# A change to a kernel

A Trainium2 kernel in raw Bass. Each change is traced through the code before it is run; then its result is given, and at the end why.

## The inputs

From the reference program:

~~~python
D_MODEL = 1024
BATCH = 1
SEQ = 256
DEPTH = 2
D_MIX = D_MODEL
D_FF = 2816
NORM_EPS = 1e-6
CONV_W = 4
A_WIDTH = 384
A_HEADS = 6
A_HEAD_DIM = A_WIDTH // A_HEADS
LRU_C = 8.0
B_WIDTH = 384
B_HEADS = 6
B_HEAD_DIM = B_WIDTH // B_HEADS
B_GROUPS = 2
B_STATE = 128
B_CHUNK = 128
B_CONV_DIM = B_WIDTH + 2 * B_GROUPS * B_STATE
B_IN = B_WIDTH + B_CONV_DIM + B_HEADS
C_WIDTH = 256
C_GROUPS = 4
C_GROUP_DIM = C_WIDTH // C_GROUPS
C_CHUNK = 128
IN_COLS = 2 * A_WIDTH + B_IN + 2 * C_WIDTH
RET_HEADS = 4
RET_QK_DIM = 128
RET_V_DIM = 128
RET_CHUNK = 128
MLA_HEADS = 8
MLA_NOPE = 64
MLA_ROPE = 32
MLA_V = 64
Q_LORA = 256
KV_LORA = 128
Q_BLOCK = 128
ROPE_THETA = 10000.0
EPS = 1e-6
RET_Q_W = RET_HEADS * RET_QK_DIM
RET_V_W = RET_HEADS * RET_V_DIM
IN_SPLITS = [RET_Q_W, RET_Q_W, RET_V_W, RET_V_W, Q_LORA, KV_LORA, MLA_ROPE]
IN_WIDTH = sum(IN_SPLITS)
IN_OFFSETS = list(np.cumsum(IN_SPLITS)[:-1])
MIX_WIDTH = RET_HEADS * RET_V_DIM + MLA_HEADS * MLA_V
def setup_inputs(seed=0):
    out = dict(first_inputs(seed))
    for name, value in second_inputs(seed + 1).items():
        if name != "x":
            out[name + "_2"] = value
    return out
def setup_inputs(seed=0):
    import zlib
    import numpy as np
    out = dict(_drawn_inputs(seed))
    spreads = {}
    factors = {'lru_b_r': 8.0,
     'lru_b_i': 8.0,
     'sgu_ln_g': 3.407,
     'sgu_ln_b': 8.0,
     'ffn1_norm_2': 8.0,
     'mix_norm_2': 4.255,
     'ret_head_norm_2': 8.0,
     'q_lat_norm_2': 8.0,
     'kv_lat_norm_2': 8.0,
     'qn_nope_2': 8.0,
     'qn_rope_2': 8.0,
     'kn_nope_2': 8.0,
     'kn_rope_2': 8.0,
     'ffn2_norm_2': 8.0}
    for name, (base, spread) in spreads.items():
        noise = np.random.default_rng([zlib.crc32(name.encode()), seed]).standard_normal(out[name].shape)
        drawn = base * np.exp(spread * noise) if base else spread * noise
        out[name] = __import__('jax').numpy.asarray(drawn.astype(out[name].dtype))
    for name, factor in factors.items():
        out[name] = (out[name] * factor).astype(out[name].dtype)
    return out
~~~

## The kernel

This version passes the check below. Parts that the changes do not touch are left out, as marked.

~~~python
import numpy as np
import concourse.bass as bass
import concourse.mybir as mybir
from concourse.alu_op_type import AluOpType as ALU
F32 = mybir.dt.float32
F32R = mybir.dt.float32r
I32 = mybir.dt.int32
ACT = mybir.ActivationFunctionType
AX = mybir.AxisListType
P = 128
T = 256
D = 1024
# ... lines 13 to 25 left out
STAGES = [("ffn", 0), ("mix1", 0), ("ffn", 1), ("ffn", 2), ("mix1", 1), ("ffn", 3),
          ("ffn", 4), ("mix2", 0), ("ffn", 5), ("ffn", 6), ("mix2", 1), ("ffn", 7)]
FFN_STAGE = [e for e, (k, _) in enumerate(STAGES) if k == "ffn"]
AFTER = ["mix1", "post", "mix1", "post", "mix2", "plain", "mix2", "end"]
LAST = CHUNKS - 1
# ... lines 31 to 35 left out
ADD_SCALE = {7: 0.5, 8: 1.0, 9: 0.5, 10: 0.5, 11: 1.0, 12: 0.5}
# ... lines 37 to 43 left out
def down_unit(e, j, i):
    return FIRST_UNIT[e] + 6 * j + 4 + i + (4 if j < LAST else 0)
# ... lines 46 to 67 left out
def turned_at(m, e, t, n):
    lo, hi = pieces(e, t)[n]
    bank = m.tr[t] if lo == 2 else m.acc[t][lo // 4]
# ... lines 71 to 82 left out
    at, out = 0, {}
# ... lines 84 to 102 left out
        at, n = CONST[name]
# ... lines 104 to 124 left out
    def up(self):
        self.raised += 1
        return self.sem, 1
    def at(self, n):
        return self.sem, n
class Steps:
    def __init__(self, nc, name, table, first):
        self.sem, self.name, self.table, self.first, self.raised = (
            nc.alloc_semaphore(name), name, table, first, 0)
# ... lines 134 to 137 left out
    def at(self, step, turn):
        return self.sem, 1 if self.first else self.table[self.name, step, turn]
class Signals:
    def __init__(self, nc, table, first):
# ... lines 142 to 156 left out
        self.stored = nc.alloc_semaphore("out_stored")
# ... lines 158 to 168 left out
        self.last_low = [Signal(nc, f"last_hidden_low_{t}") for t in two]
        self.acc_done = [Signal(nc, f"acc_done_{t}") for t in two]
# ... lines 171 to 174 left out
        self.x_ready = [Signal(nc, f"x_ready_{t}") for t in two]
# ... lines 176 to 184 left out
        self.vec = Steps(nc, "mixer_vector", table, first)
# ... lines 186 to 191 left out
class Memory:
    def __init__(self, nc):
# ... lines 194 to 202 left out
        self.gpre = self.C("gpre").rearrange("p (e k) -> p e k", e=len(STAGES))
# ... lines 204 to 210 left out
        self.cols = 15856
        self.scratch = sb("scratch", [P, self.cols])
        self.place = 0
        bank = [nc.alloc_psum_tensor(f"ps_{n}", [P, 512], F32)
                for n in ("acc00", "acc01", "acc10", "acc11", "gu0", "gu1", "tr0", "tr1")]
        self.acc = [[bank[0], bank[1]], [bank[2], bank[3]]]
        self.gu, self.tr = bank[4:6], bank[6:8]
# ... lines 218 to 221 left out
        self.hh = self.fr[:, 0:1024].rearrange("p (t n) -> p t n", t=4)
        self.hl = self.fr[:, 1024:2048].rearrange("p (t n) -> p t n", t=4)
# ... lines 224 to 231 left out
    def carve(self, at, *shape):
        n = int(np.prod(shape))
        assert at + n <= self.cols, (at, shape)
        a = self.scratch[:, at:at + n]
        self.place = at + n
# ... lines 237 to 241 left out
    def then(self, *shape):
        return self.carve(self.place, *shape)
    def C(self, name):
        at, n = CONST[name]
        return self.const[:, at:at + n]
    def p1(self, name):
        at, n = P1[name]
        return self.params[:, at:at + n]
    def p2(self, name):
        at, n = P2[name]
        return self.params[:, at:at + n]
class Mixer1:
    def __init__(self, m):
# ... lines 255 to 261 left out
        self.row = m.carve(m.place, D)
        self.conv = m.carve(m.place - D, 10, T)
# ... lines 264 to 272 left out
        self.sp = m.then(5, 15)
# ... lines 274 to 283 left out
class Mixer2:
    def __init__(self, m):
        self.gg = m.carve(0, 2, 512)
        self.turn = m.carve(0, 2, 512)
        at = m.place
# ... lines 289 to 295 left out
        q_at = m.place
        self.q, self.k = m.then(2, 768), m.then(2, 768)
        self.v = m.then(2, 512)
        qt_at = m.place
        self.row = m.carve(qt_at, D)
        self.q_t = m.carve(qt_at, 8, T)
        kt_at = m.place
        self.k_t = m.then(8, T)
        end = m.place
# ... lines 305 to 307 left out
        self.small = m.carve(m.cols - 240, 240)
        def cut(at, n):
            return self.small[:, at:at + n]
        assert end <= m.cols - 240, end
# ... lines 312 to 321 left out
        self.kr = m.carve(m.cols - 240 + 174, 2, 32)
        self.cT_h = m.fr[:, 0:768].rearrange("p (k t) -> p k t", k=3)
        self.cT_l = m.fr[:, 768:1536].rearrange("p (k t) -> p k t", k=3)
def tok(t):
    return slice(t * P, (t + 1) * P)
# ... lines 327 to 330 left out
def hidden_place(j, t):
    return 2 * (j % 2) + t
def both_places(j):
    return slice(2 * (j % 2), 2 * (j % 2) + 2)
# ... lines 335 to 343 left out
def load_first(engine, m, aps, k, half, landed):
    cols = slice(512 * k + 256 * half, 512 * k + 256 * half + 256)
    engine.dma_start(m.unit(0)[:, cols], aps["stream"][0, :, cols]).then_inc(landed, 16)
def tensor_program(nc, m, s, m1, m2):
    pe = nc.tensor
    ident = m.C("ident")
    def split_weights(u, lo, n):
        slot = u % RING
        return m.wh[:, slot, lo:lo + n], m.wl[:, slot, lo:lo + n]
    def product(out, xh, xl, weights, start, stop):
        wh, wl = weights
        pe.matmul(out, xh, wh, start=start, stop=False)
        pe.matmul(out, xh, wl, start=False, stop=False)
        return pe.matmul(out, xl, wh, start=False, stop=stop)
# ... lines 358 to 360 left out
    def turn_x(e, t, n):
        kind = STAGES[e][0]
        lo, hi = pieces(e, t)[n]
        if kind != "ffn":
            pe.wait_ge(*s.xn_ready[t].at(normed_count(e, t, n)))
        elif e:
            pe.wait_ge(*s.x_ready[t].at(2 * (e - 1) + lo // 4 + 1))
# ... lines 368 to 370 left out
        for k in range(lo, hi):
            p = pe.transpose(turned_at(m, e, t, n)[:, (k - lo) * P:(k - lo + 1) * P], source[:, t, k * P:(k + 1) * P], ident)
        p.then_inc(*s.x_turned[t].up())
    def gate_up(f, j, t, q):
        e = FFN_STAGE[f]
# ... lines 376 to 382 left out
        for kk in range(2):
            k = 2 * q + kk
            p = product(m.gu[t][:, :], m.xh[:, k, tok(t)], m.xl[:, k, tok(t)],
                        split_weights(u, 512 * kk, 512), k == 0, k == KD - 1)
# ... lines 387 to 392 left out
    def turn_last(f, t):
        pe.wait_ge(*s.hid_done[t].at(11 * f + LAST + 1))
        for i in range(2):
            p = pe.transpose(m.tr[t][:, i * P:(i + 1) * P], m.hid[:, t, i * P:(i + 1) * P], ident)
        p.then_inc(*s.turned[t].up())
    def down(f, j, t, half):
        place = hidden_place(j, t)
        if j < LAST:
            pe.wait_ge(*s.both_low.at(squared_count(f, j)))
        else:
            pe.wait_ge(*s.last_low[t].at(f + 1))
        for i in range(2):
            u = down_unit(FFN_STAGE[f], j, i)
            if half == 0 and (t == 0 or j in (0, LAST)):
                pe.wait_ge(*s.low_done.at(u + 1))
            p = product(m.acc[t][half][:, :], m.hh[:, place, tok(i)], m.hl[:, place, tok(i)],
                        split_weights(u, 512 * half, 512), j == 0 and i == 0, j == LAST and i == 1)
            if j == LAST and i == 1:
                p.then_inc(*s.acc_done[t].up())
# ... lines 412 to 417 stand in the diff
            pe.wait_ge(*s.x_split[t].at(piece_count(e, t, piece_of(e, t, q))))
        pe.wait_ge(*s.low_done.at(u + 1))
        for kk in range(2):
            k = 2 * q + kk
            p = product(out[:, 0:width], m.xh[:, k, tok(t)], m.xl[:, k, tok(t)],
                        split_weights(u, kk * width, width), k == 0, k == KD - 1)
        if q == 3:
            p.then_inc(*s.pe.done(*step))
            if t == 1:
                s.freed[u] = s.pe.at(*step)
        elif t == 1:
            release(p, u, s.unit_free)
    def out_part(e, t, u, n, xh, xl):
        if t == 0:
            pe.wait_ge(*s.low_done.at(u + 1))
        for half in range(2):
            p = product(m.acc[t][half][:, :], xh, xl, split_weights(u, 512 * half, 512), n == 0,
                        n == KD - 1)
            if n == KD - 1:
                p.then_inc(*s.acc_done[t].up())
                s.freed[u] = s.acc_done[t].at(s.acc_done[t].raised)
        if t == 1 and n < KD - 1:
            release(p, u, s.unit_free)
    def wake(n):
        pe.wait_ge(*s.setup.at(1))
        one = m.minus_half[:, 0:1]
        pe.matmul(m.tr[1][:, 0:n], one.broadcast_to([P, P]), one.broadcast_to([P, n]), start=True, stop=True)
    used = []
    def kind(t, k, of_x, of_weights):
        return pe.matmul(m.gu[t][:, :], of_x[:, k, tok(t)], of_weights[:, k // 2, 512 * (k % 2):512 * (k % 2) + 512],
# ... lines 448 to 500 left out
    def units(f, j, t, lo, hi):
        for q in range(lo, hi):
            gate_up(f, j, t, q)
    def steady(f):
        for j in range(1, LAST):
            for t in range(2):
                units(f, j, t, 0, 4)
            for t in range(2):
                down(f, j - 1, t, 0)
                down(f, j - 1, t, 1)
    def last_of_first(f):
        units(f, LAST, 0, 0, 4)
        units(f, LAST, 1, 0, 1)
        down(f, LAST - 1, 0, 0)
        turn_last(f, 0)
        down(f, LAST - 1, 0, 1)
        down(f, LAST, 0, 0)
        down(f, LAST, 0, 1)
        units(f, LAST, 1, 1, 4)
    def post(f, e):
        last_of_first(f)
        down(f, LAST - 1, 1, 0)
        down(f, LAST - 1, 1, 1)
# ... lines 524 to 527 left out
        down(f, LAST, 1, 0)
        down(f, LAST, 1, 1)
# ... lines 530 to 534 left out
    def plain(f, e):
        last_of_first(f)
        down(f, LAST - 1, 1, 0)
        turn_last(f, 1)
        down(f, LAST - 1, 1, 1)
        turn_x(e, 0, 0)
        turn_x(e, 0, 1)
        down(f, LAST, 1, 0)
        down(f, LAST, 1, 1)
        units(f + 1, 0, 0, 0, 2)
        turn_x(e, 1, 0)
        turn_x(e, 1, 1)
        units(f + 1, 0, 0, 2, 4)
        units(f + 1, 0, 1, 0, 4)
    def end(f, e):
        last_of_first(f)
        down(f, LAST - 1, 1, 0)
# ... lines 552 to 558 stand in the diff
        vu, tiles, out = zdt + 4, zdt + 8, zdt + 21
        done, A, V, G = s.pe.done, s.act, s.vec, s.pool
        conv = m1.conv
        def tile(n, out):
            u = tiles + n
            pe.wait_ge(*s.low_done.at(u + 1))
            wh, wl = split_weights(u, 0, 1024)
            for k in range(KD):
                w = slice(k * P, (k + 1) * P)
                pe.matmul(out, wh[:, w], m.xh[:, k, :], start=k == 0, stop=False)
                pe.matmul(out, wh[:, w], m.xl[:, k, :], start=False, stop=False)
                p = pe.matmul(out, wl[:, w], m.xh[:, k, :], start=False, stop=k == KD - 1)
            p.then_inc(*done(f"tile{n}", l))
# ... lines 572 to 576 left out
        def spatial():
# ... lines 578 to 582 left out
            out = m.tr[0].rearrange("p (t n) -> p t n", t=2)
# ... lines 584 to 587 left out
        def turn_spatial():
            for t in range(2):
                pe.wait_ge(*V.at(f"sg{t}", l))
            for j in range(2):
                for t in range(2):
                    p = pe.transpose(m.tr[1][:, j * T + t * P:j * T + (t + 1) * P], m1.sg[:, t, j * P:(j + 1) * P],
# ... lines 594 to 618 left out
        def chunk_scores():
            pe.wait_ge(*A.at("silu bc", l))
            pe.wait_ge(*V.at("sg low", l))
            for g in range(2):
                for c in range(2):
                    pe.matmul(m.tr[0][:, (2 * g + c) * P:(2 * g + c + 1) * P], conv[:, 3 + g, tok(c)],
                              conv[:, 5 + g, tok(c)], start=True, stop=True)
            for g in range(2):
                p = pe.transpose(m.tr[1][:, tok(g)], conv[:, 3 + g, 0:P], ident)
            p.then_inc(*done("cb", l))
        def turn_inputs(t):
            pe.wait_ge(*A.at("silu x", l))
            turn_three(lambda j: conv[:, 7 + j, tok(t)], m.gu[t], f"x turned{t}")
        def chunk_state():
            pe.wait_ge(*G.at("xdec", l))
            pe.wait_ge(*A.at("b_tok", l))
            for g in range(2):
                p = pe.matmul(m.tr[1][:, 192 * g:192 * g + 192], m1.b_tok[:, tok(g)],
                              m1.xdec[:, 192 * g:192 * g + 192], start=True, stop=True)
            p.then_inc(*done("state", l))
        def chunk_outputs(t):
# ... lines 640 to 642 left out
            for h in range(6):
                p = pe.matmul(m.gu[t][:, 64 * h:64 * h + 64], m1.diff[:, h, tok(t)],
                              m1.xdt[:, t, 64 * h:64 * h + 64], start=True, stop=True)
            p.then_inc(*done(f"y{t}", l))
        def from_state():
            pe.wait_ge(*A.at("state", l))
            pe.wait_ge(*V.at("cb", l))
            for g in range(2):
                p = pe.matmul(m.tr[0][:, 192 * g:192 * g + 192], conv[:, 5 + g, P:T],
                              m1.state[:, 192 * g:192 * g + 192], start=True, stop=True)
            p.then_inc(*done("y_off", l))
        def turn_normed(t):
            pe.wait_ge(*V.at(f"yn{t}", l))
            turn_three(lambda j: m1.y[:, t, j * P:(j + 1) * P], (m.tr[1], m.gu[0])[t], f"yn turned{t}")
        def zdt_part(t, q):
            part(e, t, zdt, q, ZDT_W, m.gu[t], True, (f"zdt{t}", l))
        def vu_part(t, q):
            part(e, t, vu, q, 512, m.tr[t], False, (f"vu{t}", l))
# ... lines 661 to 666 left out
        def output(t, n):
# ... lines 668 to 675 left out
            if k < 3:
                out_part(e, t, out + n, n, m.xh[:, k, tok(t)], m.xl[:, k, tok(t)])
            else:
                out_part(e, t, out + n, n, m1.mix_h[:, k - 3, tok(t)], m1.mix_l[:, k - 3, tok(t)])
        pe.wait_ge(s.const_loaded, 16)
        last_of_first(f)
        down(f, LAST - 1, 1, 0)
        down(f, LAST - 1, 1, 1)
# ... lines 684 to 687 left out
        down(f, LAST, 1, 0)
        down(f, LAST, 1, 1)
# ... lines 690 to 756 left out
    def mix2(f, e):
# ... lines 758 to 779 left out
        def turn_latent(t):
            pe.wait_ge(*V.at(f"lat{t}", turn))
            for j in range(3):
                p = pe.transpose(m.tr[t][:, j * P:(j + 1) * P], m2.lat[:, t, j * P:(j + 1) * P], ident)
            p.then_inc(*done(f"lat turned{t}", turn))
        def up_queries(t, i):
# ... lines 786 to 791 left out
            xh, xl = m2.cT_h[:, i, tok(t)], m2.cT_l[:, i, tok(t)]
            product(m.acc[0][0][:, :], xh, xl, split_weights(uq + i, 0, 512), i == 0, i == 1)
            p = product(m.acc[0][1][:, 0:256], xh, xl, split_weights(uq + i, 512, 256), i == 0, i == 1)
# ... lines 795 to 800 left out
        def up_keys(t):
# ... lines 802 to 805 left out
            xh, xl = m2.cT_h[:, 2, tok(t)], m2.cT_l[:, 2, tok(t)]
            product(m.acc[1][0][:, :], xh, xl, split_weights(uq + 2, 0, 512), True, True)
            p = product(m.acc[1][1][:, :], xh, xl, split_weights(uq + 2, 512, 512), True, True)
# ... lines 809 to 1026 left out
def scalar_program(nc, m, s, m1, m2, aps):
# ... lines 1028 to 1030 left out
    def split(n):
        for _ in range(n):
            u = at_unit[0]
            if u == UNITS:
                return
            act.wait_ge(*s.loaded(u))
            if u >= RING:
                act.wait_ge(*s.freed[u - RING])
            if gains[u]:
                e, k = gains[u]
                go(m.wh[:, u % RING, 0:512], m.unit(u)[:, 0:512], ACT.Copy, scale=m.gpre[:, e, k:k + 1])
                a = go(m.wh[:, u % RING, 512:1024], m.unit(u)[:, 512:1024], ACT.Copy,
                       scale=m.gpre[:, e, k + 1:k + 2])
            else:
                a = go(m.wh[:, u % RING, 0:widths[u]], m.unit(u)[:, 0:widths[u]], ACT.Copy)
            a.then_inc(*s.high_done.up())
            at_unit[0] += 1
# ... lines 1048 to 1051 left out
    def post_squares(e, t, half):
        scale = 1 / 16 if HALF_STEP[e] else 1 / 32
        act.wait_ge(*s.acc_done[t].at(2 * (e - 1) + half + 1))
        go(m.mg[:, t, 512 * half:512 * half + 512], m.acc[t][half][:, :], ACT.Square, scale=scale,
           accum_out=m.pss[:, t, half:half + 1]).then_inc(*s.post_squared[t].up())
    def x_squares(e, t, half):
        if e:
            act.wait_ge(*s.x_ready[t].at(2 * (e - 1) + half + 1))
# ... lines 1060 to 1062 left out
        go(m.mg[:, t, 512 * half:512 * half + 512], m.x[:, t, 512 * half:512 * half + 512], ACT.Square,
           scale=1 / 32, accum_out=m.xss[:, t, half:half + 1]).then_inc(*s.x_squared[t].up())
    def x_high(e, t, n):
        lo, hi = pieces(e, t)[n]
        act.wait_ge(*s.x_turned[t].at(piece_count(e, t, n)))
        go(m.xh[:, lo:hi, tok(t)], by_head(turned_at(m, e, t, n), hi - lo), ACT.Copy).then_inc(
            *s.x_high[t].up())
    def silu(f, j, t):
        act.wait_ge(*s.gu_done[t].at(11 * f + j + 1))
        if j == 0:
            act.wait_ge(*s.x_rms[t].at(FFN_STAGE[f] + 1))
        go(m.s[:, t, :], m.gu[t][:, 0:CW], ACT.Silu, scale=m.xr[:, t:t + 1]).then_inc(*s.silu_done[t].up())
    def last_high(f, t):
        act.wait_ge(*s.turned[t].at(f + 1))
        go(m.hh[:, hidden_place(LAST, t), :], m.tr[t][:, 0:CW], ACT.Copy).then_inc(*s.last_high[t].up())
    def both_high(f, j):
        act.wait_ge(*s.squared.at(squared_count(f, j)))
        go(m.hh[:, both_places(j), :], m.hid_t, ACT.Copy).then_inc(*s.both_high.up())
    def load_gain(e):
        if e:
            act.wait_ge(*s.x_ready[1].at(2 * e))
        act.dma_start(m.gpost[:, :], aps["post_gains"][e]).then_inc(s.post_gain_loaded, 16)
    def load_params(e):
        kind, l = STAGES[e]
        name, n = ("params1", P1_COLS) if kind == "mix1" else ("params2", P2_COLS)
        act.dma_start(m.params[:, 0:n], aps[name][l]).then_inc(s.params_loaded, 16)
    def load_row(e):
        mixer = m1 if STAGES[e][0] == "mix1" else m2
        act.dma_start(mixer.row, aps["gain_rows"][mixer_turn(e)]).then_inc(s.row_loaded, 16)
# ... lines 1092 to 1116 left out
    def steady(f):
        e = FFN_STAGE[f]
# ... lines 1119 to 1203 left out
    def mix1(f, e):
# ... lines 1205 to 1209 left out
        def gelu_vu(t):
            act.wait_ge(*E.at(f"vu{t}", l))
            go(m1.vu[:, t, :], m.tr[t][:, :], ACT.Gelu_apprx_tanh).then_inc(*done(f"vu{t}", l))
# ... lines 1213 to 1220 left out
        def softplus_exp():
            for step in ("dt0", "dt1", "sp lambda"):
                act.wait_ge(*V.at(step, l))
            go(m1.sp[:, 1, :], m1.sp[:, 0, :], ACT.Abs).then_inc(*done("sp abs", l))
            act.wait_ge(*s.act.at("sp abs", l))
            go(m1.sp[:, 1, :], m1.sp[:, 1, :], ACT.Exp, scale=-1.0).then_inc(*done("sp exp", l))
            go(m1.neg_a, m.p1("a_log"), ACT.Exp).then_inc(*done("neg_a", l))
        def softplus_ln():
            act.wait_ge(*V.at("sp one", l))
            go(m1.sp[:, 3, :], m1.sp[:, 2, :], ACT.Ln).then_inc(*done("sp ln", l))
# ... lines 1231 to 1234 left out
        def decay_steps(g):
            act.wait_ge(*V.at("cs", l))
            act.wait_ge(*E.at("heads", l))
            for h in range(2 * g, 2 * g + 2):
                bank = (m.acc[0][0], m.acc[0][1], m.acc[1][0])[h // 2]
                for c in range(2):
                    at = T * (h % 2) + P * c
                    a = go(m1.diff[:, h, tok(c)], bank[:, at:at + P], ACT.Relu, scale=-1.0,
# ... lines 1243 to 1248 left out
        def sg_high():
            act.wait_ge(*E.at("sg turned", l))
            go(m1.mix_h[:, 3:5, :], by_head(m.tr[1][:, :], 2), ACT.Copy).then_inc(*done("sg high", l))
# ... lines 1252 to 1280 left out
        def yn_high(t):
            act.wait_ge(*E.at(f"yn turned{t}", l))
            go(m1.mix_h[:, 0:3, tok(t)], by_head((m.tr[1], m.gu[0])[t][:, 0:384], 3),
# ... lines 1284 to 1292 left out
        def b_out():
            act.wait_ge(*E.at("cb", l))
            go(m1.b_tok, m.tr[1][:, 0:T], ACT.Copy).then_inc(*done("b_tok", l))
        def state_out():
            act.wait_ge(*E.at("state", l))
            go(m1.state, m.tr[1][:, 0:384], ACT.Copy).then_inc(*done("state", l))
# ... lines 1299 to 1305 left out
        split(1)
        silu(f, LAST, 0)
        last_high(f, 0)
        split(1)
        post_squares(e, 0, 0)
        post_squares(e, 0, 1)
        split(1)
        x_squares(e, 0, 0)
        x_squares(e, 0, 1)
        silu(f, LAST, 1)
        split(1)
        last_high(f, 1)
        split(1)
# ... lines 1319 to 1326 stand in the diff
        split(1)
        x_squares(e, 1, 0)
        x_squares(e, 1, 1)
        x_high(e, 1, 0)
        silu_z(0)
        table(GELU)
        x_high(e, 1, 1)
        split(1)
        split(1)
        split(1)
        split(1)
        gelu_vu(0)
        table(SILU)
# ... lines 1340 to 1422 left out
    def mix2(f, e):
# ... lines 1424 to 1431 left out
        def latent_high(t):
            act.wait_ge(*E.at(f"lat turned{t}", turn))
            for i in range(3):
                a = go(m2.cT_h[:, i, tok(t)], m.tr[t][:, i * P:(i + 1) * P], ACT.Copy,
# ... lines 1436 to 1455 left out
        def heads_out(t, banks, out, scale, wait, step):
            act.wait_ge(*E.at(wait, turn))
            for i in range(2):
                src = banks[i][0:96, :].rearrange("p (h t) -> p h t", h=4)
                a = go(out[0:96, 4 * i:4 * i + 4, tok(t)], src, ACT.Copy, **scale)
            a.then_inc(*done(step, turn))
        def queries_out(t):
            act.wait_ge(*V.at("gqk", turn))
            heads_out(t, m.acc[0] if t else m.tr, m2.q_t, {"scale": m2.gqk[0:96, 0:1]}, f"q turned{t}",
                      f"qT{t}")
        def keys_out(t):
            heads_out(t, m.acc[1] if t else m.tr, m2.k_t, {}, f"k turned{t}", f"kT{t}")
# ... lines 1468 to 1474 left out
        def weights_out(t, part):
            act.wait_ge(*E.at(f"p turned{t}{part}", turn))
            n = 4 // (t + 1)
            for i, bank in enumerate(m.tr):
# ... lines 1479 to 1481 left out
        def rotary_turned(t, which):
            name = ("rk", "rq")[which]
            act.wait_ge(*E.at(f"{name} turned{t}", turn))
            go((m2.rk_t, m2.rq_t)[which][:, :, tok(t)], by_head((m.acc[0] if t else m.tr)[which][:, :], 4),
# ... lines 1486 to 1493 left out
        def attended_high(t):
            act.wait_ge(*E.at(f"o turned{t}", turn))
            act.wait_ge(*E.at(f"rg{t}", turn))
            go(m.xh[:, 4:8, tok(t)], by_head((m.gu[0] if t else m.acc[1][0])[:, :], 4), ACT.Copy).then_inc(
                *done(f"o high{t}", turn))
        def retained_high(t):
            act.wait_ge(*E.at(f"y turned{t}", turn))
            act.wait_ge(*E.at(f"rg{t}", turn))
            go(m.xh[:, 0:4, tok(t)], by_head((m.gu[1] if t else m.acc[1][1])[:, :], 4), ACT.Copy).then_inc(
# ... lines 1503 to 1613 left out
    act.dma_start(m.const[:, 0:FIRST_CONST], aps["const"][:, 0:FIRST_CONST]).then_inc(s.first_const_loaded, 16)
    load_first(act, m, aps, 0, 0, s.first_landed)
    load_first(act, m, aps, 1, 0, s.loaded(0)[0])
# ... lines 1617 to 1619 left out
    for f, e in enumerate(FFN_STAGE):
        steady(f)
        {"mix1": mix1, "mix2": mix2, "post": post, "plain": plain, "end": end}[AFTER[f]](f, e + 1)
        assert f == LAST_FFN or at_unit[0] == FIRST_UNIT[FFN_STAGE[f + 1]] + 10, (f, at_unit[0])
def vector_program(nc, m, s, m1, m2):
    vec = nc.vector
    tt, ts, stt = vec.tensor_tensor, vec.tensor_scalar, vec.scalar_tensor_tensor
    widths, gains = unit_widths(), unit_gains()
    at_unit = [0]
    def split(n):
        for _ in range(n):
            u = at_unit[0]
            if u == UNITS:
                return
            w = widths[u]
            vec.wait_ge(*s.high_done.at(u))
            if gains[u]:
                e, k = gains[u]
                stt(m.wl[:, u % RING, 0:512], m.unit(u)[:, 0:512], m.gpre[:, e, k:k + 1],
                    m.wh[:, u % RING, 0:512].bitcast(F32), ALU.mult, ALU.subtract)
                v = stt(m.wl[:, u % RING, 512:1024], m.unit(u)[:, 512:1024], m.gpre[:, e, k + 1:k + 2],
                        m.wh[:, u % RING, 512:1024].bitcast(F32), ALU.mult, ALU.subtract)
            else:
                v = tt(m.wl[:, u % RING, 0:w], m.unit(u)[:, 0:w], m.wh[:, u % RING, 0:w].bitcast(F32),
                       ALU.subtract)
            v.then_inc(*s.low_done.up())
            at_unit[0] += 1
    def post_scale(e, t, half):
        vec.wait_ge(s.post_gain_loaded, 16 * e)
        vec.wait_ge(*s.post_squared[t].at(2 * (e - 1) + half + 1))
        cols = slice(512 * half, 512 * half + 512)
        tt(m.mg[:, t, cols], m.acc[t][half][:, :], m.gpost[:, cols], ALU.mult).then_inc(
            *s.post_scaled[t].up())
    def post_mean(e, t):
        vec.wait_ge(*s.post_squared[t].at(2 * e))
        ts(m.pm[:, t:t + 1], m.pss[:, t, 0:1], m.pss[:, t, 1:2], EPS * (4 if HALF_STEP[e] else 1), ALU.add,
           ALU.add).then_inc(*s.post_mean[t].up())
    def post_add(e, t, half):
        vec.wait_ge(*s.post_rms[t].at(e))
        vec.wait_ge(*s.post_scaled[t].at(2 * (e - 1) + half + 1))
        cols = slice(512 * half, 512 * half + 512)
        stt(m.x[:, t, cols], m.mg[:, t, cols], m.pr[:, t:t + 1], m.x[:, t, cols], ALU.mult,
            ALU.add).then_inc(*s.x_ready[t].up())
    def update(e, t, half):
        cols = slice(512 * half, 512 * half + 512)
# ... lines 1665 to 1670 stand in the diff
            *s.x_mean[t].up())
    def normed(e, t, n):
        lo, hi = pieces(e, t)[n]
        vec.wait_ge(*s.x_rms[t].at(e + 1))
        vec.wait_ge(s.row_loaded, 16 * (mixer_turn(e) + 1))
        row = (m1 if STAGES[e][0] == "mix1" else m2).row
        cols = slice(lo * P, hi * P)
        stt(m.mg[:, t, cols], m.x[:, t, cols], m.xr[:, t:t + 1], row[:, cols], ALU.mult, ALU.mult).then_inc(
            *s.xn_ready[t].up())
    def x_low(e, t, n):
        lo, hi = pieces(e, t)[n]
        vec.wait_ge(*s.x_high[t].at(piece_count(e, t, n)))
        tt(m.xl[:, lo:hi, tok(t)], by_head(turned_at(m, e, t, n), hi - lo),
           m.xh[:, lo:hi, tok(t)].bitcast(F32), ALU.subtract).then_inc(*s.x_split[t].up())
    def hidden(f, j, t):
        vec.wait_ge(*s.silu_done[t].at(11 * f + j + 1))
        stt(m.hid[:, t, :], m.gu[t][:, CW:2 * CW], m.xr[:, t:t + 1], m.s[:, t, :], ALU.mult,
# ... lines 1688 to 1695 left out
    def both_low(f, j):
        vec.wait_ge(*s.both_high.at(squared_count(f, j)))
        places = both_places(j)
        tt(m.hl[:, places, :], m.hid_t, m.hh[:, places, :].bitcast(F32), ALU.subtract).then_inc(*s.both_low.up())
    def last_low(f, t):
        vec.wait_ge(*s.last_high[t].at(f + 1))
        place = hidden_place(LAST, t)
        tt(m.hl[:, place, :], m.tr[t][:, 0:CW], m.hh[:, place, :].bitcast(F32), ALU.subtract).then_inc(
            *s.last_low[t].up())
# ... lines 1705 to 1707 left out
    def first_low():
        for k in range(2):
            at = slice(512 * k, 512 * k + 512)
            vec.wait_ge(*s.first_high[k].at(1))
            v = stt(m.wl[:, 0, at], m.unit(0)[:, at], m.gpre[:, 0, k:k + 1], m.wh[:, 0, at].bitcast(F32), ALU.mult,
# ... lines 1713 to 1751 left out
    def post(f, e):
# ... lines 1753 to 1756 left out
        last_low(f, 0)
# ... lines 1758 to 1766 left out
        last_low(f, 1)
# ... lines 1768 to 1784 left out
    def plain(f, e):
# ... lines 1786 to 1789 left out
        last_low(f, 0)
        split(1)
        update(e, 0, 0)
        update(e, 0, 1)
        split(1)
        hidden(f, LAST, 1)
        last_low(f, 1)
# ... lines 1797 to 1801 left out
        update(e, 1, 0)
        update(e, 1, 1)
# ... lines 1804 to 1806 left out
        x_mean(e, 1)
        x_low(e, 1, 1)
        hidden(f + 1, 0, 0)
        split(2)
        hidden(f + 1, 0, 1)
    def end(f, e):
        split(1)
        both_low(f, LAST - 1)
        split(1)
        hidden(f, LAST, 0)
        last_low(f, 0)
        update(e, 0, 0)
        update(e, 0, 1)
        hidden(f, LAST, 1)
# ... lines 1821 to 1826 stand in the diff
        own = s.vec.at
        sp = [m1.sp[:, i, :] for i in range(5)]
        def dt(t):
            vec.wait_ge(*A.at(f"z{t}", l))
            tt(sp[0][:, 6 * t:6 * t + 6], m.gu[t][:, 384:390], m.p1("dt_bias"), ALU.add).then_inc(
                *done(f"dt{t}", l))
        def conv(n):
            taps, _, j, c = conv_params(n)
            vec.wait_ge(*A.at(f"conv{n}", l))
            for i in range(3):
                if i:
                    vec.wait_ge(*own(f"tap{n} {i - 1}", l))
                back = 3 - i
                v = stt(m1.conv[:, n, back:T], m.gu[(n + 3) % 2][:, 0:T - back],
                        m.p1(taps)[:, i * c + j:i * c + j + 1], m1.conv[:, n, back:T], ALU.mult, ALU.add)
                v.then_inc(*done(f"tap{n} {i}" if i < 2 else f"conv{n}", l))
        def softplus_in():
            ts(sp[0][:, 12:15], m.p1("lambda"), -1.0, None, ALU.mult).then_inc(*done("sp lambda", l))
        def softplus_one():
            vec.wait_ge(*A.at("sp exp", l))
            ts(sp[2], sp[1], 1.0, None, ALU.add).then_inc(*done("sp one", l))
            vec.wait_ge(*own("sp one", l))
            stt(sp[1], sp[2], -1.0, sp[1], ALU.add, ALU.subtract).then_inc(*done("sp lost", l))
        def softplus_sum():
            vec.wait_ge(*A.at("sp ln", l))
            vec.reciprocal(sp[2], sp[2]).then_inc(*done("sp inverse", l))
            vec.wait_ge(*own("sp inverse", l))
            tt(sp[1], sp[1], sp[2], ALU.mult).then_inc(*done("sp part", l))
            vec.wait_ge(*own("sp part", l))
            tt(sp[3], sp[3], sp[1], ALU.subtract).then_inc(*done("sp log", l))
            vec.wait_ge(*own("sp log", l))
            stt(sp[4], sp[0], 0.0, sp[3], ALU.max, ALU.add).then_inc(*done("sp", l))
            vec.wait_ge(*own("sp", l))
            vec.wait_ge(*A.at("neg_a", l))
            stt(m1.ad.rearrange("p (c h) -> p c h", c=2), sp[4][:, 0:12].rearrange("p (c h) -> p c h", c=2),
                -1.0, each(m1.neg_a, 2), ALU.mult, ALU.mult).then_inc(*done("ad", l))
            ts(m1.slope[:, 0, :], sp[4][:, 12:15], -8.0, None, ALU.mult)
            ts(m1.slope[:, 1, :], sp[4][:, 12:15], 8.0, None, ALU.mult).then_inc(*done("slope", l))
# ... lines 1865 to 1867 left out
        def lru_scale():
            vec.wait_ge(*A.at("a squared", l))
            stt(m1.r, m1.r, 1.0, m1.q, ALU.add, ALU.mult).then_inc(*done("one less a", l))
            vec.wait_ge(*own("one less a", l))
            ts(m1.r, m1.r, LN_MIN, None, ALU.max).then_inc(*done("lru scale", l))
        def lru_scan():
            vec.wait_ge(*G.at("lru input", l))
            for j in range(3):
                v = vec.tensor_tensor_scan(m1.r[:, j, :], m1.a[:, j, :], m1.i[:, j, :], 0.0, ALU.mult,
                                           ALU.add)
# ... lines 1878 to 1882 left out
        def masked_scores():
            vec.wait_ge(*E.at("cb", l))
            tt(m1.cb.rearrange("p g (c l) -> p (g c) l", c=2), by_head(m.tr[0][:, :], 4),
               each(m.C("upper"), 4), ALU.mult).then_inc(*done("cb", l))
        def x_steps(t):
            vec.wait_ge(*E.at(f"x turned{t}", l))
            x = by_head(m.gu[t][:, 0:384], 6)
            tt(by_head(m1.xdt[:, t, :], 6), x, spread(sp[4][:, 6 * t:6 * t + 6], 64), ALU.mult).then_inc(
# ... lines 1891 to 1896 left out
        def y_from_state():
# ... lines 1898 to 1900 left out
            tt(by_head(m1.xdec, 6), by_head(m.tr[0][:, 0:384], 6), spread(m1.ecs, 64),
# ... lines 1902 to 1904 left out
            tt(m1.xd[:, 1, :], m1.xd[:, 1, :], m1.xdec, ALU.add).then_inc(*done("xd sum", l))
        def y_out(t):
            vec.wait_ge(*own("xd sum" if t else "xd0", l))
            vec.wait_ge(*E.at(f"y{t}", l))
            tt(m1.y[:, t, :], m.gu[t][:, 0:384], m1.xd[:, t, :], ALU.add).then_inc(*done(f"y{t}", l))
        def y_mean(t):
            vec.wait_ge(*A.at(f"y squared{t}", l))
            ts(m1.yss[:, t, 1:2], m1.yss[:, t, 0:1], 1 / 384, EPS, ALU.mult, ALU.add).then_inc(
                *done(f"y mean{t}", l))
        def y_norm(t):
            vec.wait_ge(*G.at(f"y rms{t}", l))
            stt(m1.y[:, t, :], m1.y[:, t, :], m1.yss[:, t, 2:3], m.p1("ssd_norm"), ALU.mult,
                ALU.mult).then_inc(*done(f"yn{t}", l))
        def yn_low(t):
            vec.wait_ge(*A.at(f"yn high{t}", l))
            tt(m1.mix_l[:, 0:3, tok(t)], by_head((m.tr[1], m.gu[0])[t][:, 0:384], 3),
               m1.mix_h[:, 0:3, tok(t)].bitcast(F32), ALU.subtract).then_inc(*done(f"yn low{t}", l))
        def v_stats(t):
# ... lines 1923 to 1927 left out
            ts(m1.rstd[:, t, 0:1], m1.mv[:, t, 1:2], EPS, None, ALU.add).then_inc(*done(f"var{t}", l))
# ... lines 1929 to 1932 left out
        def gated(t):
            vec.wait_ge(*E.at("mixed", l))
            for g in range(4):
                c = slice(64 * g, 64 * g + 64)
                v = stt(m1.sg[:, t, c], m.tr[0][:, T * t + 64 * g:T * t + 64 * g + 64], m.p1("b_s")[:, g:g + 1],
                        m1.vu[:, t, 256 + 64 * g:256 + 64 * g + 64], ALU.add, ALU.mult)
            v.then_inc(*done(f"sg{t}", l))
        def sg_low():
            vec.wait_ge(*A.at("sg high", l))
            tt(m1.mix_l[:, 3:5, :], by_head(m.tr[1][:, :], 2), m1.mix_h[:, 3:5, :].bitcast(F32),
# ... lines 1943 to 1949 left out
        last_low(f, 0)
# ... lines 1951 to 1964 left out
        last_low(f, 1)
# ... lines 1966 to 2068 left out
    def mix2(f, e):
# ... lines 2070 to 2072 left out
        def latent_means(t):
            vec.wait_ge(*A.at(f"lat squared{t}", turn))
            ts(m2.lss[:, t, 0:1], m2.lss[:, t, 0:1], 1 / 256, EPS, ALU.mult, ALU.add)
            ts(m2.lss[:, t, 1:2], m2.lss[:, t, 1:2], 1 / 128, EPS, ALU.mult, ALU.add).then_inc(
# ... lines 2077 to 2089 left out
        def head_means(t):
# ... lines 2091 to 2094 left out
            vec.tensor_reduce(ss[:, 16:24], by_head(m2.q[:, t, 512:768], 8), AX.X, ALU.add).then_inc(
# ... lines 2096 to 2098 left out
            ts(ss[:, 16:25], ss[:, 16:25], 1 / 32, EPS, ALU.mult, ALU.add).then_inc(
# ... lines 2100 to 2113 left out
        def query_rope(t):
# ... lines 2115 to 2124 left out
            tt(q[:, :, 64:96], q[:, :, 64:96], turned, ALU.add).then_inc(*done(f"q{t}", turn))
        def key_rope(t):
# ... lines 2127 to 2134 left out
            tt(kr, a, b, ALU.add).then_inc(*done(f"kr{t}", turn))
# ... lines 2136 to 2146 left out
        def largest(t, part):
            n = (t + 1) * P
            lo, hi = (4 * part, 4 * part + 4) if t else (0, 8)
            vec.wait_ge(*own(f"scores{t}{part}", turn))
            vec.tensor_reduce(m2.mx[:, t, lo:hi], m2.s[t][:, lo:hi, 0:n], AX.X, ALU.max).then_inc(
                *done(f"top{t}{part}", turn))
            vec.wait_ge(*own(f"top{t}{part}", turn))
            ts(m2.mx[:, t, lo:hi], m2.mx[:, t, lo:hi], -1.0, None, ALU.mult).then_inc(
# ... lines 2155 to 2176 left out
        def retained_means(t):
            vec.wait_ge(*A.at(f"y squared{t}", turn))
            vec.tensor_reduce(m2.rss[:, t, :], by_head(m2.y[:, t, :], 4), AX.X, ALU.add).then_inc(
                *done(f"y sums{t}", turn))
            vec.wait_ge(*own(f"y sums{t}", turn))
            ts(m2.rss[:, t, :], m2.rss[:, t, :], 1 / 128, EPS, ALU.mult, ALU.add).then_inc(
# ... lines 2183 to 2288 left out
        update(e + 1, 1, 0)
        update(e + 1, 1, 1)
# ... lines 2291 to 2302 left out
    for f, e in enumerate(FFN_STAGE):
        steady(f)
        {"mix1": mix1, "mix2": mix2, "post": post, "plain": plain, "end": end}[AFTER[f]](f, e + 1)
def gpsimd_program(nc, m, s, m1, m2, aps):
# ... lines 2307 to 2317 left out
    def angles():
# ... lines 2319 to 2334 left out
        for i, quarter in ((0, 0.25), (1, 0.0)):
# ... lines 2336 to 2340 left out
            ts(turns, red, 1.0 / two_pi, quarter, ALU.mult, ALU.add).then_inc(*step.up())
            next_step()
            ts(turns, turns, magic, None, ALU.add).then_inc(*step.up())
            next_step()
            ts(turns, turns, -magic, None, ALU.add).then_inc(*step.up())
            for p in (part1, part2, part3):
# ... lines 2347 to 2349 left out
                tt(red, red, part, ALU.add).then_inc(*step.up())
            next_step()
            ts(red, red, quarter * two_pi, None, ALU.add).then_inc(*step.up())
# ... lines 2353 to 2370 left out
    def mix1(f, e):
# ... lines 2372 to 2376 left out
        def v_gain(t):
# ... lines 2378 to 2383 left out
            tt(v, v, m.p1("ln_b"), ALU.add).then_inc(*done(f"vn{t}", l))
# ... lines 2385 to 2404 left out
        def decayed_scores():
            pool.wait_ge(*V.at("cb", l))
            pool.wait_ge(*A.at("decays", l))
            for g in range(2):
                hs = slice(3 * g, 3 * g + 3)
# ... lines 2410 to 2437 left out
    def mix2(f, e):
# ... lines 2439 to 2441 left out
        def gained(t, i, source, gain, first):
            for a in range(2):
                c = slice(16 * a, 16 * a + 16)
                g = slice(16 * (a ^ (not first)), 16 * (a ^ (not first)) + 16)
# ... lines 2446 to 2457 left out
        def rope(t, which):
# ... lines 2459 to 2470 left out
            tt(m2.rkq[:, t, which, :], m2.turn[:, 0, :], m2.turn[:, 1, :], ALU.add).then_inc(
# ... lines 2472 to 2502 left out
    pool.dma_start(m.pos_i[:, :], aps["positions"]).then_inc(s.positions_loaded, 16)
    pool.wait_ge(*s.setup.at(1))
    begin()
    for f, e in enumerate(FFN_STAGE):
        {"mix1": mix1, "mix2": mix2, "post": post, "plain": plain, "end": end}[AFTER[f]](f, e + 1)
def sync_program(nc, m, s, aps):
    sp = nc.sync
    widths = unit_widths()
    def load(u):
        w = widths[u]
        sp.dma_start(m.unit(u)[:, 0:w], aps["stream"][u, :, 0:w]).then_inc(s.loaded(u)[0], 16)
    def load_x(t, n):
        cols = slice(P * pieces(0, t)[n][0], P * pieces(0, t)[n][1])
        sp.dma_start(m.x[:, t, cols], aps["x"][:, t, cols]).then_inc(s.x_loaded[t][n], 16)
    def load_second(k):
        cols = slice(512 * k, 512 * k + 512)
        sp.dma_start(m.unit(1)[:, cols], aps["stream"][1, :, cols]).then_inc(s.loaded(1)[0], 16)
    load_x(0, 0)
    load_first(sp, m, aps, 0, 1, s.first_landed)
    load_first(sp, m, aps, 1, 1, s.loaded(0)[0])
    load_x(1, 0)
    load_x(0, 1)
    load_x(1, 1)
    load_second(0)
    load_second(1)
    load_x(0, 2)
    load_x(1, 2)
    for u in range(2, UNITS):
        if u == EARLY + RAW:
            rest = slice(FIRST_CONST, CONST_COLS)
            sp.dma_start(m.const[:, rest], aps["const"][:, rest]).then_inc(s.const_loaded, 16)
        if u >= EARLY + RAW:
# ... lines 2535 to 2546 stand in the diff
    m1, m2 = Mixer1(m), Mixer2(m)
    tensor_program(nc, m, s, m1, m2)
    scalar_program(nc, m, s, m1, m2, aps)
    vector_program(nc, m, s, m1, m2)
    gpsimd_program(nc, m, s, m1, m2, aps)
    sync_program(nc, m, s, aps)
def unit_of(w):
    return w.reshape(8, P, P).transpose(1, 0, 2).reshape(P, 8 * P)
def pairs_of(w):
    n = w.shape[1]
    return w.reshape(4, 2, P, n).transpose(0, 2, 1, 3).reshape(4, P, 2 * n)
def weight_stream(a):
    out = np.zeros((UNITS, P, 1024), np.float32)
    at = [0]
# ... lines 2561 to 2564 left out
    def ffn(w_gate, w_up, w_down):
        first = at[0]
        for j in range(CHUNKS):
            c = slice(j * CW, (j + 1) * CW)
            at[0] = first + gate_up_unit(0, j, 0)
            put(*pairs_of(np.concatenate([w_gate[:, c], w_up[:, c]], 1)))
            at[0] = first + down_unit(0, j, 0)
            put(w_down[j * CW:j * CW + P], w_down[j * CW + P:(j + 1) * CW])
        at[0] = first + FFN_UNITS
# ... lines 2574 to 2602 left out
    for l in range(LAYERS):
        for n in (1, 2):
            ffn(*(a[f"ffn{n}_w_{part}_2"][l] for part in ("gate", "up", "down")))
# ... lines 2606 to 2611 left out
def pre_gains(a):
    out = np.zeros((P, len(STAGES), KD), np.float32)
# ... lines 2614 to 2625 left out
def params1(a):
    out = np.zeros((LAYERS, P, P1_COLS), np.float32)
    for l in range(LAYERS):
# ... lines 2629 to 2645 left out
        for name, w in (("w_r", a["lru_w_r"][l]), ("w_i", a["lru_w_i"][l])):
            blocks = np.zeros((P, 3, P), np.float32)
            for h in range(6):
                c = slice(64 * (h % 2), 64 * (h % 2) + 64)
# ... lines 2650 to 2666 left out
SHAPES = {"x": (P, 2, D), "stream": (UNITS, P, 1024), "params1": (LAYERS, P, P1_COLS),
          "params2": (LAYERS, P, P2_COLS), "const": (P, CONST_COLS),
          "post_gains": (POSTS, P, D), "gain_rows": (2 * LAYERS, P, D)}
def declare(nc):
    aps = {n: nc.dram_tensor(n, s, F32, kind="ExternalInput").ap() for n, s in SHAPES.items()}
    aps["positions"] = nc.dram_tensor("positions", (P, 2), I32, kind="ExternalInput").ap()
    aps["out"] = nc.dram_tensor("out", (P, 2, D), F32, kind="ExternalOutput").ap()
    return aps
# ... lines 2675 to 2691 left out
~~~

## The check

Each version is built for the chip and then run in the instruction-level simulator with its race detector on. The run must end, and the outputs must be finite and agree with the reference within bounds. A version can fail by a data race, a semaphore race, a deadlock, NaN or inf, wrong values, a read of memory that it has not written, or a refusal by the build. The simulator fills memory that was never written with NaN and refuses most reads of bytes that still belong to an earlier tile. The race detector takes semaphore waits and drains, with what follows from them, as order. Queue order serves between TensorE's matmuls and transposes, except in the row-tile case below; on another engine it does not order a compute instruction's write after an earlier compute instruction's read, whatever the distance. It also counts as data races, when nothing orders them, two engines on one PSUM bank and 32-partition quadrant, reads included; two matmuls from different row tiles of one tiling mode into one bank and quadrant; and two Pool instructions in which different Q7 cores both read or both write the same 16 partitions, the cores being counted from each operand's start partition. A wait on an engine's compute instruction covers its earlier compute instructions. Most reads of SBUF or PSUM bytes last written under another tensor's name are refused, padding included.

## Change 1, to the kernel above

~~~diff
--- before.py
+++ after.py
@@ -412,6 +412,15 @@
                 s.freed[u] = s.acc_done[t].at(s.acc_done[t].raised)
             elif t == 1 and half == 1:
                 release(p, u, s.unit_free)
+    def last_down(f, piece):
+        place = hidden_place(LAST, 1)
+        pe.wait_ge(*s.last_low[1].at(f + 1))
+        out = m.tr[0][:, 0:256] if piece else m.acc[1][1][:, 0:256]
+        for i in range(2):
+            u = down_unit(FFN_STAGE[f], LAST, i)
+            p = product(out, m.hh[:, place, tok(i)], m.hl[:, place, tok(i)], split_weights(u, 512 + 256 * piece, 256),
+                        piece == 1 and i == 0, i == 1)
+        p.then_inc(*s.acc_done[1].up())
     def part(e, t, u0, q, width, out, first, step=None):
         u = u0 + q
         if first and piece_of(e, t, q) is not None:
@@ -552,7 +561,8 @@
         turn_last(f, 1)
         down(f, LAST - 1, 1, 1)
         down(f, LAST, 1, 0)
-        down(f, LAST, 1, 1)
+        last_down(f, 0)
+        last_down(f, 1)
     def mix1(f, e):
         l = mixer_turn(e)
         zdt = FIRST_UNIT[e]
@@ -1319,8 +1329,8 @@
         x_high(e, 0, 0)
         x_high(e, 0, 1)
         x_high(e, 0, 2)
+        split(1)
         post_squares(e, 1, 0)
-        split(1)
         post_squares(e, 1, 1)
         split(1)
         split(1)
@@ -1665,6 +1675,11 @@
         vec.wait_ge(*s.acc_done[t].at(2 * (e - 1) + half + 1))
         stt(m.x[:, t, cols], m.acc[t][half][:, :], ADD_SCALE[e], m.x[:, t, cols], ALU.mult,
             ALU.add).then_inc(*s.x_ready[t].up())
+    def last_update(e):
+        vec.wait_ge(*s.acc_done[1].at(2 * (e - 1) + 3))
+        vec.wait_ge(*s.x_ready[1].at(2 * (e - 1) + 2))
+        stt(m.x[:, 1, 768:1024], m.tr[0][:, 0:256], ADD_SCALE[e], m.x[:, 1, 768:1024], ALU.mult, ALU.add).then_inc(
+            *s.x_ready[1].up())
     def x_mean(e, t):
         vec.wait_ge(*s.x_squared[t].at(2 * e + 2))
         ts(m.xm[:, t:t + 1], m.xss[:, t, 0:1], m.xss[:, t, 1:2], EPS, ALU.add, ALU.add).then_inc(
@@ -1821,6 +1836,7 @@
         last_low(f, 1)
         update(e, 1, 0)
         update(e, 1, 1)
+        last_update(e)
     def mix1(f, e):
         l = mixer_turn(e)
         done, A, E, G = s.vec.done, s.act, s.pe, s.pool
@@ -2535,12 +2551,11 @@
             sp.wait_ge(*s.low_done.at(u - RAW + 1))
         load(u)
     n = 0
-    for t in range(2):
-        for half in range(2):
-            cols = slice(512 * half, 512 * half + 512)
-            sp.wait_ge(*s.x_ready[t].at(2 * (len(STAGES) - 1) + half + 1))
-            sp.dma_start(aps["out"][:, t, cols], m.x[:, t, cols]).then_inc(s.stored, 16)
-            n += 16
+    before = 2 * (len(STAGES) - 1)
+    for t, lo, hi, ready in ((0, 0, 512, 1), (0, 512, 1024, 2), (1, 0, 512, 1), (1, 512, 768, 2), (1, 768, 1024, 3)):
+        sp.wait_ge(*s.x_ready[t].at(before + ready))
+        sp.dma_start(aps["out"][:, t, lo:hi], m.x[:, t, lo:hi]).then_inc(s.stored, 16)
+        n += 16
     sp.wait_ge(s.stored, n)
 def build(nc, aps, table, first):
     m, s = Memory(nc), Signals(nc, table, first)
~~~

### Trace

1. The hunks in order.
- Tensor: new `last_down(f, piece)`. It writes `m.acc[1][1][:, 0:256]` or `m.tr[0][:, 0:256]`, reads `hh`/`hl` place 1 and weight columns 512:768 or 768:1024, and raises `acc_done[1]` once per call.
- Tensor `end`: `down(f, LAST, 1, 1)` becomes `last_down(f, 0)` and `last_down(f, 1)`.
- Scalar `mix1`: one `split(1)` moves ahead of `post_squares(e, 1, 0)`.
- Vector: new `last_update(e)`. It reads `tr[0]`, updates `x[:, 1, 768:1024]` and raises `x_ready[1]`.
- Vector `end`: `last_update` is called after `update(e, 1, 1)`.
- Sync: the output goes in five stores instead of four, with counts 22 + 1, 2, 3.

2. Arithmetic of `last_down`. CHUNKS is 2816/256 = 11, so LAST = 10 and `hidden_place(10, 1)` = 1, the place that `last_low(f, 1)` fills. Piece 0 has out `acc[1][1][:, 0:256]`, weights from 512 + 0 with width 256, and start `piece == 1 and i == 0` = False. It adds onto the sums of chunks 0 to 9, whose written bits stay set: the last `start=True` in that bank was chunk 0's. Piece 1 starts fresh in `tr[0]` with columns 768:1024.
Question: are the sums of chunks 0 to 9 for columns 768:1024 lost? They sit in `acc[1][1][:, 256:512]`. `update(e, 1, 1)` still reads `m.acc[t][half][:, :]`, all 512 columns, so x gains 0.5 times those partial sums. `last_update` then adds 0.5 (`ADD_SCALE[12]`) times chunk 10's share. The update is linear, with no norm on this path, so the total is right up to fp32 rounding.

3. Start flag of piece 1. `start` clears the bits of the whole `tr[0]` bank, and nothing is accumulating there. With i = 0 only the first of three matmuls has start True. With i = 1 start is False and stop is True. The Trainium skill's page on PSUM says a `first_mm` matmul overwrites and later ones add, so the 256 columns hold chunk 10's product exactly. Columns 256:512 of `acc[1][1]` never get a stop of their own; that page says `last_mm` has no observable effect on hardware and that hardware allows a synchronised read in mid-group.

4. Earlier users of `tr[0]`. `turn_last(f, 0)` writes it, ScalarE `last_high(f, 0)` reads it, and VectorE `last_low(f, 0)` reads it after waiting on `last_high[0]`. Could the new matmul overtake those reads? `last_down` begins with `pe.wait_ge(*s.last_low[1].at(f + 1))`. In vector `end`, `last_low(f, 0)` stands before `last_low(f, 1)`, so that wait covers it. `down(f, LAST, 0, 0)` also waited on `last_low[0]`, which covers the ScalarE read too. `turn_last(f, 1)` and `last_high(f, 1)` use `tr[1]`, another bank.

5. Bank sharing at the end. `update(e, 1, 1)` reads `acc[1][1]` while TensorE may be writing `tr[0]`; these are banks 3 and 6. After piece 0 TensorE never returns to `acc[1][1]`. `last_update` reads `tr[0]` only after piece 1's increment. The scalar body of `end` is left out, but the diff changes nothing in it.

6. Semaphore values for e = 12. Before this stage `acc_done[1]` stands at 22. `down(f, LAST, 1, 0)` makes it 23, `last_down(f, 0)` 24 and `last_down(f, 1)` 25. The `update` calls wait for 23 and 24, and `last_update` waits for 2*11 + 3 = 25. `x_ready[1]` goes 23, 24, then 25, and `last_update` waits for 2*11 + 2 = 24 before it touches the x columns that `update(e, 1, 1)` wrote. That closes the same-engine read-after-write. Each of the two semaphores has one raising engine, in order.

7. Weights of `last_down`. It has no wait on `low_done`. The units are `FIRST_UNIT[e] + 64` and `+ 65`. `down(f, LAST, 1, 0)` just before it on the queue takes the branch `half == 0 and (t == 0 or j in (0, LAST))` and waits for `low_done` past both. The lows are therefore in place, and the highs behind them.

8. The dropped releases. The old call freed units 64 and 65 of the last FFN. Who needs them? `split` waits on `s.freed[u - RING]` with u < UNITS. These are UNITS-2 and UNITS-1, so that index never reaches them. Printed sync loads wait on `low_done` only. No printed wait lacks its increment. The container behind `freed` is left out.

9. The moved split. In steady operation the scalar queue stands at offset 64 of 66 when `mix1` begins, going by the `+ 10` in the assert plus 9 chunks of 6. The number of splits in the unprinted head of `mix1` is not shown. If it is one, the printed ones take 65 onward and the moved one takes unit 70.
Could `freed[70 - RING]` now depend on `post_squares(e, 1, 0)`, which sits behind the split? RING is not printed. Unit 66 and beyond are first mixer units, freed only after token block 1 of x is turned and split, which already came after this split in the old order; a RING that small would have stalled the passing version. So the unit awaited is 65 or lower.

10. Who frees a unit of 65 or lower? The latest is `down(f, LAST, 1, 1)`, directly behind `down(f, LAST, 1, 0)`. Everything ahead of `down(f, LAST, 1, 0)` is independent of `post_squares(e, 1, 0)`, since that instruction itself waits for its `acc_done[1]`. `down(f, LAST, 1, 1)` waits only on `last_low[1]`, already met. TensorE therefore reaches the release without `post_squares(e, 1, 0)`, and the split's wait on `freed` cannot close a cycle. A count off by one in step 9 does not alter this argument.

11. Does the moved split lose an order? `post_squares(e, 1, 1)` still has the split ahead of it on the same queue, and its own `acc_done` wait remains. The split's slot write stays behind `freed`, and the raw data behind `loaded`. VectorE's low half waits on `high_done`, which only comes sooner or later than before. Unit order is unchanged, so gains and widths match.

12. Stores. `(1, 512, 768, 2)` waits for 24 and reads columns 512:768, while `last_update` writes 768:1024; these bytes are disjoint. `(1, 768, 1024, 3)` waits for 25. All of 0:1024 is covered for both t. The final wait is 5*16 = 80, the full count, so sharing the semaphore is harmless.

13. Operand legality. `last_update` has one PSUM tensor input, one SBUF tensor and fp32 output to SBUF, all from partition 0. The matmul output is 256 fp32 columns in one bank.

14. Weighing. No fault was met. The riskiest new access is piece 1's write into `tr[0]`, closed by `pe.wait_ge(*s.last_low[1].at(f + 1))`. The split of a half across two banks is closed by the full-width `update`. The remaining doubt lies in unseen lines around the splits and `freed`. The forecast is a pass.

Verdict before the run: it passes the check (chance of passing: 92 in 100).

### Result

The version passed the check. It also gave the right result on a Trainium2 chip.

## Why change 1 passed

A near version failed with a data race:

~~~text
PsumBankConflict: PSUM bank conflict (core 0): DVE READ(ps_acc11) and the earlier PE WRITE(ps_acc11) both use PSUM bank 3, partitions 0-31, and nothing orders them: the earlier instruction is PE instruction #8759 and engine DVE is only synchronized with PE instructions through #8755.
Prior Instruction I-10518 :  PE Matmult out=[dt.float32@ps_acc11_set+256:[[512, 128], [1, 256]]] in=[dt.float32r@sb_wh_set+7936:[[8192, 128], [1, 256]], dt.float32r@sb_fr_set+384:[[2560, 128], [1, 128]]] start_tensor_calc=False stop_tensor_calc=False tile_size=(128, 128) tile_position=(0, 0) 
[cut]
~~~

From that version to this one:

~~~diff
--- before.py
+++ after.py
@@ -416,9 +416,9 @@
         place = hidden_place(LAST, 1)
         pe.wait_ge(*s.last_low[1].at(f + 1))
-        cols = slice(256 * piece, 256 * piece + 256)
+        out = m.tr[0][:, 0:256] if piece else m.acc[1][1][:, 0:256]
         for i in range(2):
             u = down_unit(FFN_STAGE[f], LAST, i)
-            p = product(m.acc[1][1][:, cols], m.hh[:, place, tok(i)], m.hl[:, place, tok(i)],
-                        split_weights(u, 512 + 256 * piece, 256), False, piece == 1 and i == 1)
+            p = product(out, m.hh[:, place, tok(i)], m.hl[:, place, tok(i)], split_weights(u, 512 + 256 * piece, 256),
+                        piece == 1 and i == 0, i == 1)
         p.then_inc(*s.acc_done[1].up())
     def part(e, t, u0, q, width, out, first, step=None):
@@ -1676,9 +1676,9 @@
         stt(m.x[:, t, cols], m.acc[t][half][:, :], ADD_SCALE[e], m.x[:, t, cols], ALU.mult,
             ALU.add).then_inc(*s.x_ready[t].up())
-    def last_update(e, piece):
-        cols = slice(512 + 256 * piece, 512 + 256 * piece + 256)
-        vec.wait_ge(*s.acc_done[1].at(2 * (e - 1) + 2 + piece))
-        stt(m.x[:, 1, cols], m.acc[1][1][:, 256 * piece:256 * piece + 256], ADD_SCALE[e], m.x[:, 1, cols], ALU.mult,
-            ALU.add).then_inc(*s.x_ready[1].up())
+    def last_update(e):
+        vec.wait_ge(*s.acc_done[1].at(2 * (e - 1) + 3))
+        vec.wait_ge(*s.x_ready[1].at(2 * (e - 1) + 2))
+        stt(m.x[:, 1, 768:1024], m.tr[0][:, 0:256], ADD_SCALE[e], m.x[:, 1, 768:1024], ALU.mult, ALU.add).then_inc(
+            *s.x_ready[1].up())
     def x_mean(e, t):
         vec.wait_ge(*s.x_squared[t].at(2 * e + 2))
@@ -1836,6 +1836,6 @@
         last_low(f, 1)
         update(e, 1, 0)
-        last_update(e, 0)
-        last_update(e, 1)
+        update(e, 1, 1)
+        last_update(e)
     def mix1(f, e):
         l = mixer_turn(e)
~~~

The change splits the last down product so that VectorE can update x while TensorE still works. The weak place is `update(e, 1, 1)`, which reads all of `acc[1][1]` once `acc_done[1]` reaches 24, the value raised by `last_down(f, 0)`. Piece 1 is then still to run or running. The line that keeps it right is `out = m.tr[0][:, 0:256] if piece else m.acc[1][1][:, 0:256]`: piece 1 writes bank 6 while VectorE reads bank 3.

In the near version piece 1 wrote `m.acc[1][1][:, cols]` with cols 256:512, the message's write at `ps_acc11_set+256`. `last_update(e, 0)` waited for 2*11 + 2 + 0 = 24 and read columns 0:256. The message puts both in bank 3 and says DVE is synchronized only through #8755, before #8759. The columns are disjoint, but by the Trainium skill's page on PSUM a collision goes by bank and quadrant, not by address.

The sum stays whole. The full-width `update` adds the partial sums of chunks 0 to 9 for columns 768:1024, and `last_update` adds chunk 10's share from `tr[0]`, started with `piece == 1 and i == 0`. Its wait for `x_ready[1]` at 24 orders the two writes of x.

The trace in hindsight. The forecast was right. Step 5 decided it: after piece 0 TensorE never returns to `acc[1][1]`, and `last_update` waits for 25. Step 2 showed that the split sum is complete, and step 4 that `tr[0]` is free. Steps 8 to 10 rested partly on left-out lines: `freed`, RING and the head of `mix1`. The message's row of 8192 for `sb_wh`, at 1024 per slot, gives RING = 8. If the moved split takes unit 70, it waits on unit 62 of that FFN, a down unit of chunk 9, within the bound that step 9 set. The pass settles those doubts for the build and simulator, and the chip run gave the right result.

To carry over. When a matmul output is split so that another engine can read the first part early, check that the later part writes another PSUM bank or quadrant, or is ordered after the read, since disjoint columns of one bank and quadrant still conflict when nothing orders them; then check that the reader's sums still take in each share of every column once.
